# A change to a kernel

A Trainium2 kernel in Tile. Each change is traced through the code before it is run; then its result is given, and at the end why.

## The inputs

From the reference program:

~~~python
D_MODEL = 1024
BATCH = 1
SEQ = 512
DEPTH = 2
CHUNK = 64
N_META = 16
N_HEADS_A = 8
HEAD_DIM = 64
D_A = N_HEADS_A * HEAD_DIM
N_IDX_HEADS = 8
IDX_DIM = HEAD_DIM
TOPK_MAX = 256
POOL_WINDOWS = (2, 4, 8, 16)
N_POOL_GROUPS = len(POOL_WINDOWS)
D_B = D_MODEL // 2
POOL_GROUP_DIM = D_B // N_POOL_GROUPS
Q_BLOCK = 128
ROPE_THETA = 10000.0
EPS = 1e-6
NEG_INF = -1e30
IN_WIDTHS = (D_A, HEAD_DIM, HEAD_DIM, D_A, D_B, D_B, N_IDX_HEADS * IDX_DIM, IDX_DIM, N_IDX_HEADS, 2 * D_MODEL)
D_IN = sum(IN_WIDTHS)
kernel_name = 'hybrid_dsa_pool_gated_block'
_drawn_inputs = setup_inputs
def setup_inputs(seed: int = 0) -> dict:
    key = jax.random.key(seed)
    ks = jax.random.split(key, 12)
    def nrm(k, shape, scale):
        return scale * jax.random.normal(k, shape, jnp.float32)
    return {
        'x': nrm(ks[0], (BATCH, SEQ, D_MODEL), 1.0),
        'meta_tokens': nrm(ks[1], (N_META, D_MODEL), 1.0),
        'norm_gain': 1.0 + nrm(ks[2], (DEPTH, D_MODEL), 0.05),
        'w_in': nrm(ks[3], (DEPTH, D_MODEL, D_IN), D_MODEL ** -0.5),
        'q_norm_gain': 1.0 + nrm(ks[4], (DEPTH, HEAD_DIM), 0.05),
        'k_norm_gain': 1.0 + nrm(ks[5], (DEPTH, HEAD_DIM), 0.05),
        'pool_w': nrm(ks[6], (DEPTH, N_POOL_GROUPS, POOL_GROUP_DIM, POOL_GROUP_DIM), POOL_GROUP_DIM ** -0.5),
        'pool_b': nrm(ks[7], (DEPTH, D_B), 0.02),
        'pool_scale': 1.0 + nrm(ks[8], (DEPTH, D_B), 0.1),
        'w_branch_a': nrm(ks[9], (DEPTH, D_A, D_MODEL), D_A ** -0.5),
        'w_branch_b': nrm(ks[10], (DEPTH, D_B, D_MODEL), D_B ** -0.5),
        'w_out': nrm(ks[11], (DEPTH, D_MODEL, D_MODEL), D_MODEL ** -0.5),
    }
def setup_inputs(seed=0):
    import zlib
    import numpy as np
    out = dict(_drawn_inputs(seed))
    spreads = {}
    factors = {'q_norm_gain': 8.0, 'k_norm_gain': 8.0, 'pool_b': 6.016}
    for name, (base, spread) in spreads.items():
        noise = np.random.default_rng([zlib.crc32(name.encode()), seed]).standard_normal(out[name].shape)
        drawn = base * np.exp(spread * noise) if base else spread * noise
        out[name] = jnp.asarray(drawn.astype(out[name].dtype))
    for name, factor in factors.items():
        out[name] = (out[name] * factor).astype(out[name].dtype)
    return out
~~~

## The kernel

This version passes the check below. Parts that the changes do not touch are left out, as marked.

~~~python
from collections import deque
from contextlib import ExitStack, nullcontext
import concourse.bass as bass
import concourse.tile as tile
from concourse import mybir
from concourse._compat import with_exitstack
F32 = mybir.dt.float32
F32R = mybir.dt.float32r
AF = mybir.ActivationFunctionType
OP = mybir.AluOpType
AX = mybir.AxisListType
D = 1024
KT = D // 128
T = 528
NM = 16
# ... lines 16 to 22 left out
HB = 272
NCOL = 968
LB = 6
PB = 4
# ... lines 27 to 41 left out
LEAD = 5
# ... lines 43 to 47 left out
HOME = ({(0, 3): (0, 1), (1, 0): (2, 3), (1, 1): (4, 5), (1, 2): (6, 7)}, {(0, mi): (2 * mi, 2 * mi + 1) for mi in range(4)})
# ... lines 49 to 54 left out
class Metered:
    def __init__(self, engine, cost):
        self.engine, self.cost, self.us = engine, cost, 0.0
    def __getattr__(self, name):
        fn = getattr(self.engine, name)
        def call(*a, **k):
            self.us += self.cost(name, *a)
            return fn(*a, **k)
# ... lines 63 to 75 left out
def dve_cost(name, out, a=None, *rest):
# ... lines 77 to 80 left out
    return {"match_replace": 0.13, "tensor_tensor_reduce": 0.18}.get(name, 0.07) + n * each
@with_exitstack
def tile_block(ctx: ExitStack, tc: tile.TileContext, x, meta, w_in, pool_w, w_a, w_b, w_out, rows, hgain, c_tab, out):
    nc = tc.nc
    act, gp = nc.scalar, nc.gpsimd
    pe, dve = Metered(nc.tensor, pe_cost), Metered(nc.vector, dve_cost)
    one = ctx.enter_context(tc.tile_pool(name="one", bufs=1))
    wpool = ctx.enter_context(tc.tile_pool(name="wpool", bufs=2))
    tmp = ctx.enter_context(tc.tile_pool(name="tmp", bufs=2))
# ... lines 90 to 101 left out
    for l in range(2):
# ... lines 103 to 105 left out
        chunks.append([(wi[:, :, 2176:2432], 0)])
        plain.add(len(chunks))
        chunks.append([(wi[:, :, 512:640], 0), (wi[:, :, 2688:2816], 128)])
# ... lines 109 to 123 left out
    W = {"load": 0, "prep": 0, "use": 0}
# ... lines 125 to 130 left out
        raws[c] = [wpool.tile(shape, F32, tag="raw", name="raw", bufs=4) for s in range(2)]
# ... lines 132 to 146 left out
    prep_q = deque()
    hold = [10 ** 6]
    popped = [0]
    progress = {}
    def prep_one():
        popped[0] += 1
        prep_q.popleft()()
    def w_tile():
        return wpool.tile([128, 1024], F32R, tag="w", name="w", bufs=8)
    def w_prep_enqueue(casts_first=False, after=None):
# ... lines 157 to 165 left out
        if c in mixed:
            prep_q.extend(mixed_prep(c))
            return
        if c in joint:
            prep_q.extend(joint_prep(c))
# ... lines 171 to 195 left out
        def minus(s):
            t = split(1)
            act.activation(t, raws[c][s], AF.Copy, scale=-1.0)
            gp.dma_start(t, raws[c][s], accum_op=OP.add)
        def plus(s):
            t = split(0)
            act.copy(t, raws[c][s])
            if s == 1:
                del raws[c]
                w_load()
                with tc.issue_after(added[0]):
                    first_sum(c + 1)
        def highs():
            with tc.issue_after(after) if after else nullcontext():
                high(0)
                high(1)
        if casts_first:
            prep_q.extend((highs, lambda: low(0), lambda: low(1)))
        elif c in by_dma:
            prep_q.extend((lambda: minus(0), lambda: minus(1), lambda: plus(0)))
            if c in metas:
                prep_q.append(lambda: meta_queries(metas[c], raws[c]))
            prep_q.append(lambda: plus(1))
        else:
            prep_q.extend((lambda: high(0), second, lambda: low(1)))
    def joint_prep(c):
# ... lines 222 to 226 left out
        def place(p, which):
            if not two:
                two.append(one.tile([128, 2, 1024], F32R, tag="D", name="wj"))
                two.append(one.tile([128, KT * T], F32R, tag="C", name="KI"))
                KI[0] = two[1][:, :2 * T].rearrange("p (s t) -> p s t", s=2)
            if which == 0 and p < 2:
                t = two[0][:, p]
            elif which == 0 or p == 0:
                i = 2 * T + 1024 * (p - 2 if which == 0 else 2)
# ... lines 236 to 238 left out
            t = t[:, :2 * (256 + KV)].rearrange("p (k e) -> p k e", k=2)
            (his, los)[which].extend(t[:, k] for k in range(2))
            return t
        def high(p):
            t = place(p, 0)
            for e, r in parts(p, 0):
                with tc.issue_after(squared[0]) if squared[0] else nullcontext():
                    act.copy(t[:, :, e], r)
            return t
        def low(p):
            t = place(p, 1)
            for e, r in parts(p, 0):
                dve.tensor_sub(t[:, :, e], r, f(hi[p][:, :, e]))
            if p == 3:
                del raws[c]
                w_load()
        hi = {}
        def step(highs, lows):
            for p in highs:
                hi[p] = high(p)
# ... lines 259 to 265 stand in the diff
        if c in mixed:
            with tc.issue_after(summed[0]) if summed[0] else nullcontext():
                summed[0] = gp.dma_start(raws[c][0][:, 1], raws[c][0][:, 0], accum_op=OP.add).ins
    def mixed_prep(c):
        r0, r1 = raws[c]
        blk = {"a11": r0[:, 0], "a21": r0[:, 1], "a12": r1[:, 0], "a22": r1[:, 1]}
        src = {"a11": "a11", "a12": "a12", "a22": "a22", "s3": "a21", "s2": "s2", "s1": "a11", "s4": "a12"}
        ops = ready[c]
        soon = c <= len(chunks) - 2
        def hi(n):
            t = w_tile().rearrange("p (s k e) -> p s k e", s=2, k=4)
            ops[n] = t
            with marked():
                act.copy(t[:, 0], blk[src[n]])
        def lo(n):
            if n in SOFT.get(c - len(chunks) // 2, ()):
                with marked():
                    act.activation(ops[n][:, 1], blk[src[n]], AF.Copy, scale=-1.0)
                gp.dma_start(ops[n][:, 1], blk[src[n]], accum_op=OP.add)
            else:
# ... lines 286 to 290 left out
        def i1():
# ... lines 292 to 295 left out
            gp.dma_start(blk["a12"], blk["s2"], accum_op=OP.add)
# ... lines 297 to 319 left out
            w_load()
        def counted(fn):
            def item():
                fn()
                progress[c] += 1
            return item
        progress[c] = 0
        return [counted(fn) for fn in (i0, i1, i2, i3, i4, i5, i6, i7, i8)]
    def flush_prep():
        while prep_q:
            prep_one()
    def chunk(ahead=True):
        flush_prep()
        c = W["use"]
        W["use"] += 1
        if ahead:
            w_prep_enqueue()
        return ready.pop(c)
    pend = deque()
# ... lines 339 to 346 stand in the diff
                try:
                    next(fill[0])
                    break
                except StopIteration:
                    fill.popleft()
    credit = [0.0]
    sel = deque()
    spare, seen, share = [0.0], [0.0, 0.0], [FULL]
    trickle = deque()
    def half_done():
        for _ in range(2):
            if trickle:
                trickle.popleft()()
        credit[0] += rate[0] / 2
        n = int(credit[0])
        credit[0] -= n
        pump(n)
    def group_done():
        count[0] += 1
        due = [p for p in pend if p[0] <= count[0]]
        for p in due:
            pend.remove(p)
# ... lines 369 to 371 left out
        if prep_q and hold[0]:
# ... lines 373 to 377 left out
        while spare[0] > 0 and sel:
# ... lines 379 to 385 left out
    def flush():
        while pend:
            pend.popleft()[1]()
    def drain():
        while fill:
# ... lines 391 to 410 left out
        ps = bank("d")
# ... lines 412 to 415 left out
    first, kv = w_place(), w_place()
# ... lines 417 to 420 left out
    for s in range(2):
        w_fetch(first, s)
# ... lines 423 to 437 left out
    RES = [one.tile([128, KT, T], F32, tag="R", name="res")]
    dram = ctx.enter_context(tc.tile_pool(name="dram", bufs=1, space=bass.MemoryType.DRAM))
    KK = one.tile([128, 2, T], F32R, name="KK")
    KI = {}
# ... lines 442 to 454 left out
    def sheet(n, name):
        if n > HB:
            return tmp.tile([128, 544], F32, tag="L", name=name, bufs=LB)
        return tmp.tile([128, HB], F32, tag="tt", name=name, bufs=6)
    def tables(l, keys):
        if keys:
            gk = tmp.tile([128, 64], F32, tag="gk", name="gk", bufs=1)
            gp.tensor_scalar(gk, gains[:, 1, l], -0.125, None, op0=OP.mult)
        g = gk if keys else gains[:, 0, l]
        def bc(g):
            return g[:, None, :].to_broadcast([128, 5, 64])
        def sw(g):
            return g.rearrange("p (a d) -> p a d", a=2)[:, None, ::-1, :].to_broadcast([128, 5, 2, 32])
        s4 = stab.rearrange("p t (a d) -> p t a d", a=2)
        gp.tensor_tensor(Cg, ctab, bc(g), op=OP.mult)
        gp.tensor_tensor(Sg.rearrange("p t (a d) -> p t a d", a=2), s4, sw(g), op=OP.mult)
    def inv_rms(o, i, eng=gp, more=None):
# ... lines 472 to 476 left out
        return gp.tensor_tensor(o, o, half, op=OP.pow).ins
    hhi = one.tile([128, KT, T], F32R, name="hhi")
    hlo = one.tile([128, KT, T], F32R, name="hlo")
    H = hhi, hlo
    NF = [None]
    NM = []
    def norm_half(l, hf, rstd, lag=1, pool=(1, 3, 5, 7), warm_up=False):
        a, n = (0, HB) if hf == 0 else (HB, T - HB)
        rb = bank("a")
        for t in ((0, 1, 2) if hf == 0 else (3, 4)):
# ... lines 487 to 492 left out
        if hf == 0:
            NF[0] = [one.tile([128, 4, T], F32, tag=tag, name="nf") for tag in ("Ahi", "Alo")]
        nf = [NF[0][k // 4][:, k % 4, a:a + n] for k in range(KT)]
        for k in range(KT + lag):
# ... lines 497 to 501 left out
            if k >= lag:
                j = k - lag
                (gp if j in pool else dve).tensor_sub(hlo[:, j, a:a + n], nf[j], f(hhi[:, j, a:a + n]))
        return end.ins
# ... lines 506 to 511 left out
    def meta_sum(ps, n, then):
        part = tmp.tile([128, HB], F32, tag="tt", name="part", bufs=6)
        act.copy(part[:, :n], ps[:, :n])
        def add():
            total = bank("a")
            pe.matmul(total[:16, :n], fold[:, :16], part[:, :n], start=True, stop=True)
            then(total)
        later(add, 1)
    def meta_queries(g, raw):
        ps = bank("v")
        by_columns(ps, 256, [(lambda k: NM[k // 4][:, k % 4, :], lambda k: raw[k // 4][:, k % 4, :])])
        dst = qm[:, 4 * g:4 * g + 4, :]
        later(lambda: meta_sum(ps, 256, lambda total: q_post(0, total, True, dst, g)), 1)
    def tok_group(t, w, mid=None, e=256):
        s, m = TOK[t]
        ps = bank("d")
        for h in H:
# ... lines 529 to 532 left out
            if mid:
                mid(h is hlo)
# ... lines 535 to 541 left out
    def plain_trio(raw, mid):
# ... lines 543 to 546 left out
        mid()
# ... lines 548 to 550 left out
        ps = bank("v" if t == 4 else "d")
# ... lines 552 to 557 left out
        ps = bank("d")
# ... lines 559 to 570 left out
    def kv_post(l, t, ps, near=False):
# ... lines 572 to 578 left out
        t1 = tmp.tile([128, HB], F32, tag="tt", name="t1", bufs=6)
        t2 = tmp.tile([128, HB], F32, tag="tt", name="t2", bufs=6)
        v1 = t1[:m, :128].rearrange("p (g d) -> p g d", g=2)
        for g, (C, S) in enumerate(((Cg, Sg), (ctab, stab))):
            dve.tensor_tensor(v1[:, g], p2[:, g], C[:m, t], op=OP.mult)
            dve.tensor_tensor(t2[:m, 64 * g:64 * g + 64].rearrange("p (a d) -> p a d", a=2),
                              p2[:, g].rearrange("p (a d) -> p a d", a=2)[:, ::-1, :],
                              S[:m, t].rearrange("p (a d) -> p a d", a=2), op=OP.mult)
        if t:
            act.activation(V[:, t - 1, :], ps[:, 64:128], AF.Copy, scale=0.5)
            act.activation(wab[:, t - 1], ps[:, 192:200], AF.Abs, scale=IDX_SCALE)
            act.activation(wsg[:, t - 1], ps[:, 192:200], AF.Sign, scale=-1.0 if t == 1 else 1.0)
        else:
            act.activation(VM, ps[:m, 64:128], AF.Copy, scale=0.5)
            def meta_values():
                rp = bank("a")
                pe.matmul(rp[:, :64], repl, VM, start=True, stop=True)
                vs = tmp.tile([128, HB], F32R, tag="tt", name="vs", bufs=6)
                act.copy(vs[:, :64], rp[:, :64])
                dve.tensor_sub(vs[:, 64:128], rp[:, :64], f(vs[:, :64]))
                for hh in range(2):
                    dve.tensor_scalar(BV[:, hh], f(vs[:, :64]), hm4[:, hh:hh + 1], None, op0=OP.mult)
# ... lines 601 to 607 stand in the diff
        def second():
            dve.tensor_scalar(t1[:m, :64], t1[:m, :64], rk[:m], None, op0=OP.mult)
            act.copy(k4[:, :, 0], b1)
        def third():
            dve.tensor_sub(k4[:, :, 1], b1, f(k4[:, :, 0]))
        def trans():
            tp = bank("a", F32R)
            for j in range(4):
                pe.transpose(tp[:, j * 128:j * 128 + m], ks[:m, j, :], identr[:m, :m])
            t4 = f(tp).rearrange("p (g j c) -> p g j c", g=2, j=2)
            act.copy(KK[:, :, s:s + m], t4[:, 0, :, :m])
            act.copy(KI[0][:, :, s:s + m], t4[:, 1, :, :m])
        for fn, n in zip((second, third, trans), KVN[t] if near else (1, 2, 4)):
            later(fn, n)
    def q_post(t, ps, normed, dst, g=0, near=False):
        s, m = TOK[t]
        p3 = ps[:m, :256].rearrange("p (h d) -> p h d", h=4)
        t1 = tmp.tile([128, HB], F32, tag="tt", name="t1", bufs=6)
        t2 = tmp.tile([128, HB], F32, tag="tt", name="t2", bufs=6)
        v1 = t1[:m, :256].rearrange("p (h d) -> p h d", h=4)
        C, S = (Cg[:m, t], Sg[:m, t]) if normed else (ctab[:m, t], stab[:m, t])
        dve.tensor_tensor(v1, p3, C[:, None, :].to_broadcast([m, 4, 64]), op=OP.mult)
        dve.tensor_tensor(t2[:m, :256].rearrange("p (h a d) -> p h a d", h=4, a=2), swapped(ps[:m, :256], 4),
                          S.rearrange("p (a d) -> p a d", a=2)[:, None, :, :].to_broadcast([m, 4, 2, 32]), op=OP.mult)
        if normed:
            sq = tmp.tile([128, HB], F32, tag="tt", name="sq", bufs=6)
            act.activation(sq[:m, :256], ps[:m, :256], AF.Square, scale=HD ** -0.5)
            ss = small(4, "ss4")
            rq = small(4, "rq")
        def norms():
            dve.tensor_reduce(ss[:m], sq[:m, :256].rearrange("p (h d) -> p h d", h=4), axis=AX.X, op=OP.add)
            inv_rms(rq[:m] if t == 0 else RQ[:, t - 1, 4 * g:4 * g + 4], ss[:m], gp if l else dve)
        if normed and t == 0:
            norms()
        added[0] = gp.tensor_tensor(t1[:m, :256], t1[:m, :256], t2[:m, :256], op=OP.add).ins
        if normed or near:
            qs = tmp.tile([128, 544], F32R, tag="L", name="qs", bufs=LB)[:, :512].rearrange("p (h c) -> p h c", h=4)
        else:
            qs = tmp.tile([128, 4, 128], F32R, tag="P", name="qs", bufs=PB)
        def second():
            if normed and t == 0:
                dve.tensor_tensor(v1, v1, rq[:m, :, None].to_broadcast([m, 4, 64]), op=OP.mult)
            act.copy(qs[:m, :, 0:64], v1)
            if normed and t:
                norms()
        def third():
            dve.tensor_sub(qs[:m, :, 64:128], v1, f(qs[:m, :, 0:64]))
        def trans():
            tp = bank("a", F32R)
            for h in range(4):
                pe.transpose(tp[:, h * 128:h * 128 + m], qs[:m, h, :], identr[:m, :m])
            act.copy(dst, f(tp).rearrange("p (h c) -> p h c", h=4)[:, :, :m])
        later(second, 1)
        later(third, 1 if near else QN if normed else QI)
        later(trans, JT if near else QN + 1 + l if normed else QI + 1)
    SC = {}
    def index_steps(i, g, qS):
        n = NK[i]
        for hh in range(4):
# ... lines 667 to 675 left out
            later(lambda h=h, r=r: accumulate(i, h, r), 1)
            yield
    def accumulate(i, h, r):
# ... lines 679 to 684 left out
        if h == NH - 1:
# ... lines 686 to 689 left out
            if i % 2:
                sel.append(topk_steps([i - 1, i]))
    def topk_steps(tiles):
# ... lines 693 to 702 left out
        eng = dve if tiles[0] else gp
# ... lines 704 to 709 left out
    SIL = {}
    split_q = []
    def attention(ensure, later_rate, on):
        st, pvs, pms, turned = {}, {}, {}, []
        mid = iter(())
        def logits(u):
            i, j = divmod(u, 4)
            if j == 0:
                ensure(i)
                pms[i] = tmp.tile([128, NH, 16], F32, tag="pm", name="pm")
                if i == 0:
                    gp.tensor_scalar(NR, RQ, -1.0, None, op0=OP.mult)
            st[u] = []
            for hh in range(2):
                h = 2 * j + hh
                qS = QS[i, h // 4][:, h % 4, :]
                for pi, (o, w) in enumerate(KPARTS[i]):
# ... lines 727 to 729 left out
                    st[u].append((hh, pi, o, w, ps))
# ... lines 731 to 749 left out
        def scale(u):
# ... lines 751 to 755 left out
            for hh in range(2):
# ... lines 757 to 760 left out
                (gp if j < 3 else dve).tensor_scalar(pms[i][:, 2 * j + hh, :], L[hh][:, 0:16], rs[:, hh:hh + 1], None, op0=OP.mult)
            st[u] = L
        def turn(u):
# ... lines 764 to 766 left out
            for b0 in range(1, i + 2, 2):
# ... lines 768 to 775 left out
                pts.append((bs, pt))
# ... lines 777 to 786 left out
        def meta_split(i):
# ... lines 788 to 791 left out
            later(lambda: dve.tensor_sub(p4[:, :, 1], src, f(p4[:, :, 0])), 1)
# ... lines 793 to 802 left out
        def gated(i):
            s = TOK[i + 1][0]
            dst = SIL["a"][:, :, s:s + 128]
            dve.tensor_tensor(dst, pvs[i].rearrange("p (a c) -> p a c", a=4), dst, op=OP.mult)
            split_q.append((s, 128))
        for u in range(-1, 18):
            while u == 4 and not SIL["ready"]:
                yield
            mid = meta_attn(qm) if u == 6 and l == 0 else mid if u == 7 else iter(())
# ... lines 812 to 821 left out
            next(mid, None)
# ... lines 823 to 827 left out
            if 1 <= u <= 16:
                turned.append(u - 1)
                if u % 4 == 0 or (u > 8 and u % 2 == 0):
                    while turned:
# ... lines 832 to 836 left out
            next(mid, None)
# ... lines 838 to 842 left out
            next(mid, None)
            yield
    def meta_attn(qm):
        ps = bank("a")
# ... lines 847 to 868 left out
        dst = SIL["a"][:, :, 0:16]
        dve.tensor_tensor(dst, pv[:, :64].rearrange("p (a c) -> p a c", a=4), dst, op=OP.mult)
        split_q.append((0, 16))
        yield
    def sums_of_h(l, s0, n2):
        ts_ = one.tile([128, 2, 2, 4, T // 2], F32R, tag="R", name="hsum")
        c0, c1 = slice(s0, s0 + n2), slice(s0 + n2, s0 + 2 * n2)
        far = dram.tile([128, 2, 2, 2, n2], F32, name=f"far{l}")
        nf = NF[0]
        t1_ = []
        def sums(g):
# ... lines 880 to 885 left out
            act.copy(ts_[:, 1, 0, k, :n2], a1)
            act.copy(ts_[:, 0, 0, k, :n2], b1)
        def lows(g):
# ... lines 889 to 892 left out
            dve.tensor_sub(ts_[:, 1, 1, k, :n2], a1, f(ts_[:, 1, 0, k, :n2]))
            dve.tensor_sub(ts_[:, 0, 1, k, :n2], b1, f(ts_[:, 0, 0, k, :n2]))
        back = {}
        def fetch(w, g):
            if (w, g) == (0, 1):
                back[w, g] = [(slice(k, k + 1), sheet(n2, "hsheet")[:, None, :n2]) for k in (2, 3)]
            else:
                t = sheet(T, "hsheet")
                back[w, g] = [(slice(2 * g, 2 * g + 2), t[:, :2 * n2].rearrange("p (k c) -> p k c", k=2))]
            for k, t in back[w, g]:
                dma(t, far[:, w, g, k.start - 2 * g:k.stop - 2 * g])
        def high(w, g):
            if w == 0 and not t1_:
                t1_.append(one.tile([128, 2, 4, T // 2], F32R, tag="Alo", name="hsum1"))
            for k, t in back[w, g]:
                act.copy(H[0][:, k, c1] if w else t1_[0][:, 0, k, :n2], t)
        def low(w, g):
            for k, t in back.pop((w, g)):
                hi, lo = [H[s][:, k, c1] if w else t1_[0][:, s, k, :n2] for s in range(2)]
                dve.tensor_sub(lo, t, f(hi))
        early = deque([lambda: sums(0), lambda: lows(0), lambda: sums(1), lambda: lows(1)])
        late = deque([lambda: fetch(1, 0), lambda: fetch(1, 1), lambda: high(1, 0), lambda: low(1, 0),
                      lambda: high(1, 1), lambda: low(1, 1), lambda: fetch(0, 0), lambda: fetch(0, 1)])
        def last_sum():
            for g in range(2):
                high(0, g)
            for g in range(2):
                low(0, g)
        operands = {
            "a11": lambda s, k: H[s][:, k, c0],
            "a12": lambda s, k: H[s][:, 4 + k, c0],
            "s4": lambda s, k: H[s][:, 4 + k, c1],
            "s1": lambda s, k: t1_[0][:, s, k, :n2],
            "s2": lambda s, k: ts_[:, 0, s, k, :n2],
            "s3": lambda s, k: ts_[:, 1, s, k, :n2],
            "a22": lambda s, k: H[s][:, k, c1],
        }
# ... lines 930 to 936 stand in the diff
        w_prep_enqueue()
        bs = [bank("d") for _ in range(3)]
        U, S, X = (bs[i] for i in ROLES[r % 3])
        done = [0]
        def product(ps, name, start):
            while progress[c] <= NEEDS[name]:
                prep_one()
            B, wt = operands[name], ops[name]
            for k in range(4):
                for e, (x, y) in enumerate(((0, 0), (0, 1), (1, 0))):
                    pe.matmul(ps[:, :n2], wt[:, x, k], B(y, k), start=start and k == e == 0,
                              stop=k == 3 and e == 2, skip_group_check=True)
# ... lines 949 to 955 stand in the diff
            mark[0] = act.copy(o, ps[:, :n2]).ins
            return o
        product(U, "a11", True)
        p1 = out(U, "p1")
        end()
        product(X, "a12", True)
        end()
        product(U, "s2", False)
        u = out(U, "u2")
        total(0, 0, X, p1)
        end()
        product(S, "s1", True)
        p5 = out(S, "p5")
        end()
        if mid:
            mid()
        product(U, "s3", False)
        total(1, 1, U, p5)
        end()
        product(S, "s4", False)
        total(0, 1, S, u)
        end()
        product(U, "a22", False)
        direct(1, 0, U[:, :n2])
        end()
        ready.pop(c)
    def mix_gates(sa, zb, ta, s0, n2, operands, splits, alos):
        base = popped[0] - progress[W["use"]]
        for q in range(-2, 8):
            if q == -1:
                share[0] = FULL
            def gate(eh, t, src, in_sheet=False):
                j = 2 * q + eh
                sign = -1.0 if eh else 1.0
                cs = slice(s0 + t * n2, s0 + (t + 1) * n2)
                if q < 0:
                    th = sheet(n2, "th")[:, :n2]
                    act.activation(th, src, AF.Tanh, scale=0.5)
                    d = sa[:, j + 4, cs]
                    later(lambda: dve.scalar_tensor_tensor(d, th, sign, src, op0=OP.add, op1=OP.mult),
                          3 if in_sheet else 2)
                elif q < 4:
                    th = src if in_sheet else sheet(n2, "th")[:, :n2]
                    act.activation(th, src, AF.Tanh, scale=0.5 * sign)
                    d = zb[:, j, cs]
                    later(lambda: dve.scalar_tensor_tensor(d, th, 1.0, d, op0=OP.add, op1=OP.mult), 2)
                else:
                    act.activation(ta[j - KT][:, cs], src, AF.Tanh, scale=0.5 * sign)
            def total(eh, t, ps, part):
                cs = slice(s0 + t * n2, s0 + (t + 1) * n2)
                o = sa[:, 2 * q + eh + 4, cs] if q < 0 else sheet(n2, "c")[:, :n2]
                dve.tensor_tensor(o, ps[:, :n2], part, op=OP.add)
                gate(eh, t, o, True)
# ... lines 1009 to 1015 stand in the diff
    def sums_of_first(ta, n2):
        c0, c1 = slice(0, n2), slice(n2, 2 * n2)
        t1 = one.tile([128, 2, 4, n2], F32R, tag="D", name="osum1")
        own = {}
        def sums(ks, part):
            for k in ks:
                a0, a1, b0, b1 = ta[k][:, c0], ta[k][:, c1], ta[4 + k][:, c0], ta[4 + k][:, c1]
                if part == 0:
                    dve.tensor_tensor(a0, a0, a1, op=OP.subtract)
                    act.copy(t1[:, 0, k], a0)
                elif part == 1:
                    dve.tensor_tensor(a1, b1, a1, op=OP.subtract)
                elif part == 2:
                    dve.scalar_tensor_tensor(b1, b1, -1.0, a0, op0=OP.mult, op1=OP.subtract)
                else:
                    dve.scalar_tensor_tensor(b0, b1, -1.0, b0, op0=OP.mult, op1=OP.subtract)
        src = {2: lambda k: ta[4 + k][:, c1], 3: lambda k: ta[k][:, c1], 4: lambda k: ta[4 + k][:, c0]}
        def high(n, k):
            if n not in own:
                own[n] = one.tile([128, 2, 4, n2], F32R, tag={2: "Ahi", 3: "Alo", 4: "C"}[n], name=f"osum{n}")
            act.copy(own[n][:, 0, k], src[n](k))
            if n in OPOOL:
                act.activation(own[n][:, 1, k], f(own[n][:, 0, k]), AF.Copy, scale=-1.0)
                gp.dma_start(own[n][:, 1, k], src[n](k), accum_op=OP.add)
# ... lines 1040 to 1042 left out
        def low1(k):
            dve.tensor_sub(t1[:, 1, k], ta[k][:, c0], f(t1[:, 0, k]))
# ... lines 1045 to 1056 left out
        operands = {
# ... lines 1058 to 1060 left out
            "s1": lambda s, k: t1[:, s, k],
# ... lines 1062 to 1065 left out
        return sums, items, low1, operands
    def sums_of_merged(ta):
        c0, c1 = slice(16, 272), slice(272, 528)
        t1 = one.tile([128, 2, 4, 256], F32R, tag="D", name="osum1")
        t4 = []
        t2 = [tmp.tile([128, 4, 128], F32R, tag="P", name="osum2", bufs=PB).rearrange("p (s a) c -> p s (a c)", s=2)
# ... lines 1072 to 1074 left out
        def first(k):
            a0, a1 = ta[k][:, c0], ta[k][:, c1]
            dve.tensor_tensor(a0, a0, a1, op=OP.subtract)
            act.copy(t1[:, 0, k], a0)
            later(lambda: dve.tensor_sub(t1[:, 1, k], a0, f(t1[:, 0, k])), 1)
        def sums(k):
# ... lines 1081 to 1083 left out
            act.copy(t2[k][:, 0], b1)
            act.copy(t3[k][:, 0], a1)
        def lows(k):
            dve.tensor_sub(t2[k][:, 1], ta[4 + k][:, c1], f(t2[k][:, 0]))
# ... lines 1088 to 1091 left out
        def last_high(k):
            if not t4:
                t4.append(one.tile([128, 2, 4, 256], F32R, tag="C", name="osum4"))
# ... lines 1095 to 1097 left out
        operands = {
# ... lines 1099 to 1101 left out
            "s1": lambda s, k: t1[:, s, k],
            "s2": lambda s, k: t2[k][:, s],
# ... lines 1104 to 1106 left out
        return first, sums, lows, fourth, last_high, last_low, operands
    def turned_out(j, t):
# ... lines 1109 to 1112 left out
        ot = tmp.tile([128, HB], F32, tag="tt", name="ot", bufs=6)
# ... lines 1114 to 1116 left out
    def mix_out(operands):
        base = popped[0] - progress[W["use"]]
        for q in range(2):
            def add(eh, t, src):
# ... lines 1121 to 1123 left out
                later(lambda: turned_out(j, t), 2)
            def total(eh, t, ps, part):
# ... lines 1126 to 1128 left out
            group_of_products(q, base, 256, operands, total, add)
# ... lines 1130 to 1133 left out
    def x_half(hf, after=None):
        a, n = (0, HB) if hf == 0 else (HB, T - HB)
        ts_ = (0, 1, 2) if hf == 0 else (3, 4)
        raised, marks = None, []
        for t in ts_:
            s, m = TOK[t]
            src = mt if t == 0 else xt[:, t - 1, :]
            if t == 2:
# ... lines 1142 to 1144 left out
                squared = act.activation(junk[:m, :D // 2], src[:, D // 2:], AF.Square, scale=D ** -0.5,
                                         accum_out=ss1[:m]).ins
            else:
                with tc.issue_after(after) if after else nullcontext():
                    squared = act.activation(junk[:m], src, AF.Square, scale=D ** -0.5, accum_out=ss0[:m, t:t + 1]).ins
            marks.append(squared)
        for c in (slice(0, 2), slice(2, 3)) if hf == 0 else (slice(3, 5),):
            with tc.issue_after(raised) if raised else nullcontext():
                raised = inv_rms(rstd[:, c], ss0[:, c], more=ss1 if c.start == 2 else None)
        return marks
    def x_turned(tiles, squared):
        for t in tiles:
# ... lines 1157 to 1159 left out
            for k0 in range(0, KT, kk):
# ... lines 1161 to 1164 left out
                with tc.issue_after(squared):
# ... lines 1166 to 1172 left out
    for b in range(2):
        NM.append(tmp.tile([128, 4, 32], F32, tag="pm", name="nm"))
# ... lines 1175 to 1177 left out
    gp.tensor_tensor(hm4, hmask[:, 0:4], hmask[:, 4:8], op=OP.add)
    tables(0, True)
    hooks = {0: lambda: None}
    ends = []
    for l in range(2):
        full = [(0, 0, HB, 0), (1, HB, T - HB, 0)]
        halves = full if l == 0 else [(1, 16, T - 16, 0)]
        if l == 0:
            KI[0] = one.tile([128, 2, T], F32R, tag="C", name="KI")
        rate[0], share[0] = R_IDX, FULL
        def index_queries(t, g, w, mid=None, e=256):
            qi = tmp.tile([128, 4, 128], F32R, tag="B", name="qi", bufs=8)
            ps = tok_group(t, w, mid, e)
            later(lambda: q_post(t, ps, False, qi, near=e > 256), 1)
            if e > 256:
                later(lambda: kv_post(l, t, ps[:, 256:], True), 1)
            later(lambda: fill.append(index_steps(t - 1, g, qi)), JF if e > 256 else FI)
# ... lines 1195 to 1200 left out
        if l == 0:
            raised = x_half(1, halved)
            hooks[1] = lambda hf: x_turned((3 + hf,), raised[hf])
            for t in (1, 2):
                later(lambda t=t, ps=pss[t]: kv_post(l, t, ps), 1)
            later(lambda ps=pss[0]: meta_sum(ps, KV, lambda total: kv_post(l, 0, total)), 1)
            group_done()
        else:
            W["prep"] += 1
            for t in range(1, 5):
                mid = {4: lambda second: [prep_one() for _ in range(2)] if second else None,
                       2: lambda second: hooks[1](second)}.get(t)
                index_queries(t, 0, w, mid, 256 + KV)
# ... lines 1214 to 1218 left out
                if t == 1:
# ... lines 1220 to 1222 left out
                    later(lambda ps=ps: meta_sum(ps, KV, lambda total: kv_post(l, 0, total, True)), 1)
# ... lines 1224 to 1226 left out
        for what, t in (("q", 1), ("q", 2), ("k", 3), ("k", 4), ("q", 3), ("q", 4)) if l == 0 else ():
            if what == "k":
                ps = plain_group(t, raws[kv])
                later(lambda t=t, ps=ps: kv_post(l, t, ps), 1)
            else:
                index_queries(t, 0, w, hooks[1] if t == 1 else None)
                if (l, t) == (0, 1):
                    ends.append(norm_half(0, 1, rstd, LAG1))
            group_done()
            if (what, t) == ("q", 2):
                w_prep_enqueue(True, ends[0])
            if (what, t) == ("k", 4):
                del raws[kv]
                w_load()
        w = chunk()
        kept = dram.tile([128, KT, T], F32, name=f"kept{l}")
        for t in range(1, 5):
            index_queries(t, 1, w)
            for k in (2 * t - 2, 2 * t - 1):
                dma(kept[:, k, :], RES[0][:, k, :])
            group_done()
        s0, n2 = (0, T // 2) if l == 0 else (16, (T - 16) // 2)
        early, late, last_sum, operands = sums_of_h(l, s0, n2)
        def queries(g):
            w = chunk()
# ... lines 1252 to 1262 stand in the diff
            for mi in range(2):
                j = 2 * c + mi
                for hf, a, n, o in halves:
                    ps = dense(w, mi, a, n)
                    th = sheet(n, "th")
                    act.activation(th[:, :n], ps[:, :n], AF.Tanh, scale=0.5)
                    later(lambda th=th, ps=ps, j=j, a=a, n=n: dve.scalar_tensor_tensor(
                        sb[:, j, a:a + n], th[:, :n], 1.0, ps[:, :n], op0=OP.add, op1=OP.mult), 1)
                    group_done()
                    if hf and early:
                        early.popleft()()
        pw = tmp.tile([128, 4, 128], F32, tag="B", name="pw", bufs=8)
        nc.sync.dma_start(pw, pool_w[l].rearrange("g c d -> c g d"))
        mhi = one.tile([128, 4, T], F32R, tag="Ahi", name="mhi")
        mlo = one.tile([128, 4, T], F32R, tag="Alo", name="mlo")
        def finish(j, u, cur):
            dve.scalar_tensor_tensor(cur[:, 16:544], cur[:, 16:544], 1.0 / (2 << j), u[:, 16:544], op0=OP.mult,
                                     op1=OP.subtract)
        def mix(j, u, pj, l=l, pw=pw, sb=sb, mhi=mhi, mlo=mlo, halves=halves):
# ... lines 1282 to 1284 left out
            for hf, a, n, o in halves:
                ps = bank("a")
                pe.matmul(ps[:, :n], pw[:, j, :], pj[:, 16 + a:16 + a + n], start=True, stop=True)
                pss.append(ps)
            def second():
                for (hf, a, n, o), ps in zip(halves, pss):
# ... lines 1291 to 1293 left out
            def third():
                for hf, a, n, o in halves:
                    dve.scalar_tensor_tensor(mlo[:, j, a:a + n], sb[:, j, a:a + n], s, f(mhi[:, j, a:a + n]),
                                             op0=OP.mult, op1=OP.subtract)
            later(second, 1)
            later(third, 2)
        drain()
        for c in (1, 0):
            w = chunk()
            for mi in (1, 0):
                j = 2 * c + mi
                u = tmp.tile([128, 544], F32, tag="L", name="u", bufs=LB)
                gp.memset(u[:, 0:16], 0.0)
                for hf, a, n, o in full:
                    ps = dense(w, mi, a, n)
# ... lines 1309 to 1311 left out
                for e in range(j + 1):
# ... lines 1313 to 1315 left out
                    gp.tensor_tensor(nxt[:, lo_:544], cur[:, lo_:544], cur[:, lo_ - d:544 - d], op=OP.add)
                    other = cur if cur is not u else None
                    cur = nxt
                gp.tensor_tensor(cur[:, 16:32], cur[:, 16:32], rect[:, j, :], op=OP.mult)
                later(lambda j=j, u=u, cur=cur: finish(j, u, cur), UF + j // 2)
                later(lambda j=j, u=u, cur=cur: mix(j, u, cur), UF + 1 + l + j // 2)
        zb = one.tile([128, KT, T], F32, tag="C", name="zb")
# ... lines 1323 to 1325 left out
        sa = one.tile([128, 4, T], F32, tag="D", name="sila")
        SIL.update(a=sa, ready=False)
        def attend():
            def ensure(i):
                while len(sel) > (1 if i < 2 else 0):
# ... lines 1331 to 1337 left out
        late.appendleft(lambda: None)
        for c in range(2):
# ... lines 1340 to 1343 left out
            for mi in range(4):
                j = 4 * c + mi
                if l and j == KT - 1:
                    spare[0] -= 1.8
                for hf, a, n, o in halves:
                    ps = dense(w, mi, a, n, (mhi, mlo), 4)
                    act.copy(zb[:, j, a:a + n], ps[:, :n])
                    if late and (l == 1 or hf):
                        late.popleft()()
                    group_done() if hf else half_done()
        hold[0] = 10 ** 6
        last_sum()
        fill.append(attend())
        rate[0] = R_ATT[l][0]
        ahi = one.tile([128, 4, T], F32R, tag="Ahi", name="ahi")
        alo = one.tile([128, 4, T], F32R, tag="Alo", name="alo")
        alo_q = []
        def splits():
            while split_q:
                a, n = split_q.pop(0)
                act.copy(ahi[:, :, a:a + n], sa[:, :, a:a + n])
                alo_q.append((a, n))
        def alos(keep=0):
            while len(alo_q) > keep:
                a, n = alo_q.pop(0)
                dve.tensor_sub(alo[:, :, a:a + n], sa[:, :, a:a + n], f(ahi[:, :, a:a + n]))
        mix_gates(sa, zb, ta, s0, n2, operands, splits, alos)
        drain()
        splits()
        alos()
        flush()
        for c in range(2):
            w = chunk()
            if l == 0 and c:
# ... lines 1378 to 1386 stand in the diff
                    dve.tensor_add(d, d, zb[:, j, a:a + n])
                    act.copy(hhi[:, j, a:a + n], d)
                    if j < KT - 1:
                        pool_end = gp.tensor_sub(hlo[:, j, a:a + n], d, f(hhi[:, j, a:a + n]))
                        added[0] = pool_end.ins
                    else:
# ... lines 1393 to 1405 stand in the diff
        if l == 0:
            sq = tmp.tile([128, 544], F32, tag="L", name="sqs", bufs=LB)
            mm = one.tile([128, 5], F32, name="msq")
            dve.memset(mm, 1.0)
            def squares(j, cs, d):
                n = cs.stop - cs.start
                t = tmp.tile([128, HB], F32, tag="tt", name="tq", bufs=6)
                act.activation(t[:, :n], d, AF.Square, scale=D ** -0.5)
                gp.tensor_tensor(sq[:, cs], sq[:, cs], t[:, :n], op=OP.add)
            def out_group(w, mi, j, halves):
                for hf, a, n, o in halves:
                    ps = dense(w, mi, a, n, late="k" if j == hf == 0 else False)
                    d = RES[0][:, j, a:a + n]
                    dve.scalar_tensor_tensor(d, ps[:, :n], 0.5, d, op0=OP.mult, op1=OP.add)
                    if j == 0:
                        act.activation(sq[:, a:a + n], d, AF.Square, scale=D ** -0.5)
                    elif j < KT - 1:
                        t = tmp.tile([128, HB], F32, tag="tt", name="tq", bufs=6)
                        act.activation(t[:, :n], d, AF.Square, scale=D ** -0.5)
                        gp.tensor_tensor(sq[:, a:a + n], sq[:, a:a + n], t[:, :n], op=OP.add)
                    else:
                        t = last[hf] = tmp.tile([128, HB], F32, tag="tt", name="tl", bufs=6)
                        squared[0] = act.activation(t[:, :n], d, AF.Square, scale=D ** -0.5).ins
                    group_done()
            last = {}
            def stats(hf):
                sp = bank("a")
                for t in ((0, 1, 2) if hf == 0 else (3, 4)):
                    s, m = TOK[t]
                    o = s - hf * HB
                    pe.matmul(sp[:m, t:t + 1], sq[:, s:s + m], ones, start=True, stop=False)
                    pe.matmul(sp[:m, t:t + 1], last[hf][:, o:o + m], ones, start=False, stop=True)
                c = slice(0, 3) if hf == 0 else slice(3, 5)
                for m, cc in ((16, slice(0, 1)), (128, slice(1, 3))) if hf == 0 else ((128, c),):
# ... lines 1440 to 1443 left out
            for mi in range(2):
                out_group(w, mi, mi, halves)
            while trickle:
                trickle.popleft()()
            base = popped[0] - progress[W["use"]]
            for q in range(2):
                def add(eh, t, src):
                    j = 2 + 2 * q + eh
                    cs = slice(t * n2, (t + 1) * n2)
# ... lines 1453 to 1455 left out
                def total(eh, t, ps, part):
                    o = sheet(n2, "c")[:, :n2]
                    dve.tensor_tensor(o, ps[:, :n2], part, op=OP.add)
                    add(eh, t, o)
                group_of_products(q, base, n2, operands, total, add)
# ... lines 1461 to 1463 left out
            with tc.issue_after(mark[0]):
                tables(1, True)
            for hs in (halves[:1], halves[1:]):
                for mi in range(2):
                    out_group(w, mi, 6 + mi, hs)
# ... lines 1469 to 1471 left out
            hooks = {0: lambda: stats(1), 1: lambda hf: None if hf else norm_half(1, 1, mm, LAG3)}
        else:
            def rows(c, t, w, half=lambda: None):
# ... lines 1475 to 1478 left out
                rt = tmp.tile([128, HB], F32, tag="tt", name="rt", bufs=6)
                mark[0] = act.copy(rt[:, :256], tp[:, :256]).ins
# ... lines 1481 to 1490 left out
                ot = tmp.tile([128, HB], F32, tag="tt", name="ot", bufs=6)
# ... lines 1492 to 1494 left out
            for t in range(1, 5):
                first(t - 1)
                later(lambda k=t - 1: sums(k), 1)
                later(lambda k=t - 1: lows(k), 2)
# ... lines 1499 to 1502 left out
            later(lambda: [fourth(k) for k in range(4)], 1)
            later(lambda: [last_high(k) for k in (0, 1)], 1)
            later(lambda: [last_high(k) for k in (2, 3)], 2)
            later(lambda: [last_low(k) for k in (0, 1)], 3)
            later(lambda: [last_low(k) for k in (2, 3)], 4)
            mix_out(operands)
            rows(1, 4, w, flush)
_INS = ['x', 'meta_tokens', 'w_in', 'pool_w', 'w_branch_a', 'w_branch_b', 'w_out']
_OUT = (1, 512, 1024)
# ... lines 1512 to 1516 left out
def _tables():
    import numpy as np
    inv = np.array(_INV_FREQ, np.uint32).view(np.float32)
    ang = (np.arange(T, dtype=np.float32)[:, None] * inv[None, :]).astype(np.float64)
# ... lines 1521 to 1534 left out
def kernel(**inputs):
# ... lines 1536 to 1543 left out
    given += [("rows", np.concatenate(rows)), ("head_gains", np.concatenate(heads)), ("tables", _tables())]
    for name, a in given:
        arrays[f"in_{name}_dram"] = a
        args.append(nc.dram_tensor(f"in_{name}_dram", a.shape, mybir.dt.from_np(a.dtype), kind="ExternalInput").ap())
    args.append(nc.dram_tensor("out_0_dram", _OUT, F32, kind="ExternalOutput").ap())
# ... lines 1549 to 1552 left out
~~~

## The check

Each version is built for the chip and then run in the instruction-level simulator with its race detector on. The run must end, and the outputs must be finite and agree with the reference within bounds. A version can fail by a data race, a semaphore race, a deadlock, NaN or inf, wrong values, a read of memory that it has not written, or a refusal by the build. The simulator fills memory that was never written with NaN and refuses most reads of bytes that still belong to an earlier tile. Tile gives a tile its slot at its first write; tiles of one tag take their slots in the order in which the code first writes them, while other ready work may be reordered; a deadlock over slots is found when the kernel is built. The race detector takes semaphore waits and drains, with what follows from them, as order. Queue order serves between TensorE's matmuls and transposes, except in the row-tile case below; on another engine it does not order a compute instruction's write after an earlier compute instruction's read, whatever the distance. It also counts as data races, when nothing orders them, two engines on one PSUM bank and 32-partition quadrant, reads included; two matmuls from different row tiles of one tiling mode into one bank and quadrant; and two Pool instructions in which different Q7 cores both read or both write the same 16 partitions, the cores being counted from each operand's start partition. A wait on an engine's compute instruction covers its earlier compute instructions. Most reads of SBUF or PSUM bytes last written under another tensor's name are refused, padding included.

## Change 1, to the kernel above

~~~diff
--- before.py
+++ after.py
@@ -259,7 +259,7 @@
             for p in lows:
                 low(p)
         return [lambda a=a: step(*a) for a in JOINT]
-    added, mark, summed, squared = [None], [None], [None], [None]
+    added, mark, summed, squared, turned_in = [None], [None], [None], [None], [None]
     def marked():
         return tc.issue_after(mark[0]) if mark[0] else nullcontext()
     def first_sum(c):
@@ -339,8 +339,8 @@
     fill = deque()
     count = [0]
     rate = [1]
-    def later(fn, n=2):
-        pend.append((count[0] + n, fn))
+    def later(fn, n=2, first=False):
+        (pend.appendleft if first else pend.append)((count[0] + n, fn))
     def pump(n=1):
         for _ in range(n):
             while fill:
@@ -601,7 +601,7 @@
                     dve.scalar_tensor_tensor(BV[:, hh], f(vs[:, 64:128]), hm4[:, 2 + hh:3 + hh], f(BV[:, hh]),
                                              op0=OP.mult, op1=OP.add)
             later(meta_values, 3)
-        gp.tensor_tensor(t1[:m, :128], t1[:m, :128], t2[:m, :128], op=OP.add)
+        turned_in[0] = gp.tensor_tensor(t1[:m, :128], t1[:m, :128], t2[:m, :128], op=OP.add).ins
         ks = tmp.tile([128, 4, 128], F32R, tag="P", name="ks", bufs=PB)
         k4 = ks[:m].rearrange("p (g a) (b d) -> p g a b d", g=2, b=2)
         b1 = v1[:, :, None, :].to_broadcast([m, 2, 2, 64])
@@ -930,7 +930,7 @@
         return early, late, last_sum, operands
     ROLES = [(0, 1, 2), (2, 0, 1), (1, 2, 0)]
     NEEDS = {"a11": 2, "a12": 2, "s2": 4, "s1": 5, "s3": 6, "s4": 7, "a22": 8}
-    def group_of_products(r, base, n2, operands, total, direct, mid=None):
+    def group_of_products(r, base, n2, operands, total, direct, mid=None, last=False):
         c = W["use"]
         W["use"] += 1
         ops = ready[c]
@@ -949,7 +949,7 @@
         def end():
             done[0] += 1
             group_done()
-            while prep_q and (popped[0] < base + 9 * r + LEAD + done[0] * 9 // 7 or (mid and done[0] > 4)):
+            while prep_q and (popped[0] < base + 9 * r + LEAD + done[0] * 9 // 7 or (last and done[0] > 4)):
                 prep_one()
         def out(ps, name):
             o = sheet(n2, name)[:, :n2]
@@ -1009,7 +1009,7 @@
             if q >= 4:
                 for j in (2 * q - KT, 2 * q + 1 - KT):
                     ta[j] = tmp.tile([128, T], F32, tag="B", name="ta", bufs=8)
-            group_of_products(q + 2, base, n2, operands, total, gate, alos if q == 7 else None)
+            group_of_products(q + 2, base, n2, operands, total, gate, alos if q >= 6 else None, q == 7)
             splits()
             if q == -1:
                 later(lambda: SIL.update(ready=True), 4)
@@ -1252,11 +1252,12 @@
             for t in range(1, 5):
                 dst = QS[t - 1, g] = tmp.tile([128, 4, 128], F32R, tag="B", name="qq", bufs=8)
                 ps = tok_group(t, w)
-                later(lambda t=t, ps=ps, dst=dst: q_post(t, ps, True, dst, g), 1)
+                later(lambda t=t, ps=ps, dst=dst: q_post(t, ps, True, dst, g), 1, l == 1)
                 group_done()
         if l:
             credit[0], spare[0] = 0.6, CAP
-        tables(l, False)
+        with tc.issue_after(turned_in[0]):
+            tables(l, False)
         sb = one.tile([128, 4, T], F32, tag="D", name="silb")
         for c in range(2):
             w = chunk()
@@ -1378,9 +1379,12 @@
                 osums, oitems, low1, operands = sums_of_first(ta, n2)
             if l and c:
                 first, sums, lows, fourth, last_high, last_low, operands = sums_of_merged(ta)
-            for mi in range(4):
+            pieces = [(mi, h) for mi in range(4) for h in (halves if l == 0 else [(0, 16, HB - 16, 0), (1, HB, T - HB, 0)])]
+            if l and c == 0:
+                pieces[1:3] = pieces[2:0:-1]
+            for mi, (hf, a, n, o) in pieces:
                 j = 4 * c + mi
-                for hf, a, n, o in (halves if l == 0 else [(0, 16, HB - 16, 0), (1, HB, T - HB, 0)]):
+                if True:
                     ps = dense(w, mi, a, n, (ahi, alo), 4, True)
                     d = ta[j][:, a:a + n]
                     dve.scalar_tensor_tensor(d, d, 1.0, ps[:, :n], op0=OP.add, op1=OP.mult)
@@ -1393,13 +1397,13 @@
                         dve.tensor_sub(hlo[:, j, a:a + n], d, f(hhi[:, j, a:a + n]))
                     if hf:
                         group_done()
-                if l == 0 and c:
+                if l == 0 and c and hf:
                     for ks, part in OWHEN.get(mi, ()):
                         osums(ks, part)
                         if part == 0:
                             for k in ks:
                                 later(lambda k=k: low1(k), 1)
-                for k in HOME[l].get((c, mi), ()):
+                for k in HOME[l].get((c, mi), ()) if hf else ():
                     if k == 0:
                         RES[0] = one.tile([128, KT, T], F32, tag="R", name="res")
                     dma(RES[0][:, k, :], kept[:, k, :])
~~~

### Trace

1. Hunks in order.
 - `turned_in` is a new one-element list beside `added`.
 - `later` gains `first`, choosing `pend.appendleft`.
 - `kv_post` stores the `.ins` of its gpsimd add.
 - `group_of_products` gains `last`, which replaces `mid` in the prep-pacing test.
 - `mix_gates` passes `alos` as `mid` for q 6 and 7, and `last` for q 7. This touches tile `alo`, tag "Alo", `bufs=1`.
 - `queries` puts `q_post` at the front of `pend` in layer 1 (tag "tt", 6 slots; tag "L").
 - `tables(l, False)` is traced under `tc.issue_after(turned_in[0])` (`Cg`, `Sg`).
 - The branch-A dense loop is flattened into `pieces`; layer 1, c = 0 swaps two entries (PSUM banks, `ta`, `hhi`, `hlo`).

2. `turned_in`: can it be None, or name an instruction traced later? `kv_post` for t = 3 and 4 in layer 0 is queued with `later(..., 1)` and followed by `group_done()`, well before `tables(0, False)`. In layer 1 the value already exists, and each `index_queries(t, 0, w, mid, 256 + KV)` queues a fresh one. The edge therefore points at an already traced Pool instruction, and the block's instructions are `gp.tensor_tensor` on the same engine. That is a backward NoSync edge and, slot waits apart, cannot form a cycle. `gp` is the plain engine, and `.ins` on its result is the form used by `added[0]`.

3. Does the edge remove any order on `Cg`/`Sg`? It only adds one. The reads in `kv_post` (`C[:m, t]`, `S[:m, t]`) and the writes in `tables` are on tracked tiles, so the write-after-read waits stay generated. `tables` stays in the same place in the code.

4. `first`: with count = n, `later(q_post, 1, True)` puts `(n+1, fn)` leftmost; the next line is `group_done()`, which sets count to n+1. `due` is a list taken in `pend` order, so `q_post(t)` now runs ahead of the older due items rather than after them. `l == 1` is evaluated at the call, and `t`, `ps`, `dst` are bound as defaults. `pend.remove(p)` compares tuples, and each closure is distinct. `second`, `third` and `trans` are still appended at the right. Nothing is lost or run twice.

5. Does `q_post(t)` read something an overtaken item was to write? It reads `ps` (its own bank), `Cg` and `Sg`; it writes fresh `t1`, `t2`, `sq`. `RQ[:, t - 1, ...]` is written in `norms`, called from `second` for t ≥ 1, which has not moved to the front. The overtaken items are the earlier t's `second`/`third`/`trans` and other delayed steps; those printed touch their own tiles. `added[0]` still names an already traced Pool instruction. Values are unchanged.

6. Slots of "tt" after this move. Trips t = 1, 2 take three tiles each: six. At t = 3, three more are wanted before `second(2)` is traced. The `t2` tiles are free after their Pool adds. `sq(1)` is freed by `norms` in `second(1)`, already traced. `t1(1)` and `t1(2)` wait for `third`, and `sq(2)` for `second(2)`. That is three held, three free. At t = 4, the possible holders are `t1` of 1 to 3 and `sq(3)`, and `third`/`second` need no further "tt" slot: they write `qs`, tag "L". `QN` is left out, so whether those steps come before the first write is not seen. No printed "tt" request stands between them and completion, so the reorder likely makes no ring by itself.

7. `mid` at q = 6. `mid()` comes after `product(S, "s1", True)` of that group and calls `alos()`, which runs `dve.tensor_sub(alo[:, :, a:a + n], ...)`. `alo` has tag "Alo", one slot. The preceding tile of that tag is `hsum1` (`t1_`), and `"s1": lambda s, k: t1_[0][:, s, k, :n2]` is read again in the group at q = 7. Formerly the first write stood after the last such read. Now, if `alo_q` is non-empty at q = 6, it stands one group ahead of it. Does that corrupt `hsum1`? The slot is given at the first write, and the release of `hsum1` depends on all its accessors, the q = 7 matmuls included. The subtraction therefore waits, and the bytes are not overwritten.

8. Does the wait become a deadlock? The ring would need the q = 7 "s1" product to depend on the waiting subtraction. Its inputs are `t1_`, already complete from `last_sum`; the weight operands from `mixed_prep` (tags "w"/"raw"); and bank "d", freed by `total`/`out` of earlier products or by `direct`. None reads `alo`: its reader is `dense(w, mi, a, n, (ahi, alo), 4, True)` after `mix_gates`. The sheets and `th` are of tags "tt" and "L", and `ta` of "B"; none requires "Alo". Other ready DVE work (`total`, the gate steps, weight lows) may be ordered ahead of the waiting subtraction. The next "Alo" tile after `alo` comes after the dense phase.

9. Reads held by that waiting subtraction: `sa[:, :, a:a+n]` and `ahi[:, :, a:a+n]`. Later `gated(i)` writes and `splits` copies go to other token columns, each 16 or 128 wide, so true dependences do not join. Were they tracked as overlapping spans, `gated` could wait for q = 7's "s1"; that product takes bank "d" and still does not read `sa`. Bank allocation is partly left out, so this remains the one spot not fully seen.

10. Coverage of `alo`: `alo_q` is emptied by popping at q 6 and q 7, then by the final `splits()`, `alos()`. Each piece enters `alo_q` only after its `act.copy(ahi...)`. All 528 columns (16 and four times 128) are subtracted before the dense reads, for each layer as before.

11. `last` preserves the pacing: previously `mid` was set only at q = 7, and `(last and done[0] > 4)` is true for exactly the same group. At q = 6 the prep condition is as it was. `mix_out` and the layer-0 products pass neither, giving `last=False`.

12. `pieces`, layer 0: eight entries in the former order, mi 0 with halves 0, 1, then mi 1, and so on. `if l == 0 and c and hf` and `HOME ... if hf` run once per mi, after its second half, as the old dedented lines did.

13. `pieces`, layer 1, c = 0: `pieces[2:0:-1]` is entries 2, 1, so the order is (0,h0), (1,h0), (0,h1), (1,h1), then mi 2, 3 unchanged. Every (mi, half) occurs once. `j = 4 * c + mi` is recomputed each time, and `d`, `zb`, `hhi`, `hlo` slices are disjoint by j and half. `first`/`sums` on `ta` are called later. `RES` is replaced at (0,h1), still before its k = 1 load and every other k. Three bank requests in a row are each emptied by their own `scalar_tensor_tensor`, so no bank waits on a later piece.

14. Weighing: values and coverage are unchanged, and no untracked access is introduced. The riskiest new access is the q = 6 write of `alo` into the slot `hsum1` still holds. It closes because nothing before `dense(w, mi, a, n, (ahi, alo), 4, True)` reads `alo`, so the q = 7 product can go first. The residual risk is a slot deadlock at build through left-out bank code. The forecast is a pass.

Verdict before the run: it passes the check (chance of passing: 71 in 100).

### Result

The version deadlocked.

~~~text
DeadlockException: Deadlock detected!
Tile res_4812 (needed by I-4813, InstDMACopy from kernel.py::1409) is waiting for a slot of tag 'R' of pool 'one' (bufs=1); all of that tag's slots are held by hsum_889.
Tile alo_2577 (needed by I-4469, InstTensorTensor from kernel.py::62) is waiting for a slot of tag 'Alo' of pool 'one' (bufs=1); all of that tag's slots are held by hsum1_2569.
Tile raw_4602 (needed by I-4604, InstDMACopy from kernel.py::141) is waiting for a slot of tag 'raw' (without tag= or offset=, a tile's tag is its name) of pool 'wpool' (bufs=4); all of that tag's slots are held by raw_4217, raw_4218, raw_4461, raw_4462.
If the tiles on a line above must be live at the same time, raise bufs= for their tag or give some of them another tag.
  line 1553, in kernel: with tile.TileContext(nc) as tc:
~~~

## Trying a fix

Steps 7 and 8 found this wait of `alo_2577` on `hsum1_2569` in the one-slot tag "Alo" and dismissed it. `alos if q >= 6 else None` set it off; `res_4812` and `raw_4602` likely stall behind it. A repair must keep the first write of `alo` after the q = 7 "s1" reads.

~~~diff
--- before.py
+++ after.py
@@ -1010,5 +1010,5 @@
                 for j in (2 * q - KT, 2 * q + 1 - KT):
                     ta[j] = tmp.tile([128, T], F32, tag="B", name="ta", bufs=8)
-            group_of_products(q + 2, base, n2, operands, total, gate, alos if q >= 6 else None, q == 7)
+            group_of_products(q + 2, base, n2, operands, total, gate, alos if q == 7 else None, q == 7)
             splits()
             if q == -1:
~~~

With `mid` passed only at q = 7, the first subtraction into `alo` again follows the last product that reads `hsum1`, so the one slot can be released before it is wanted. Popping from `alo_q` still covers every piece. The new `last` argument, the reordered `q_post`, the Pool edge and `pieces` stay. The remaining risk is a second slot ring or race from the moved `q_post` or the swapped pieces, which this deadlock could have hidden. Chance of passing: 86 in 100.

The patched version passed the check.

The run confirms that bringing the first write of `alo` back to q = 7 removes the deadlock; the patched version was not run on a chip. The patch cures the fault and gives up one part of the change, the subtractions at q = 6. With that gone, `last` selects the same group that `mid` does. The moved `q_post`, the Pool edge and `pieces` passed together, and none of them was tested alone. The try's "must" is too strict: the message also names more `bufs=` or another tag, and with a slot of its own `alo` would not wait for `hsum1`, if SBUF has the room. That was not tried.

## Why change 1 failed

The first write of a tile in a one-slot tag waits for every access to the tag's previous tile, here the "s1" reads of the q = 7 group. Nothing that those reads need may stand behind the waiting write. Before the change, `mid` was given only at q = 7 and called after `product(S, "s1", True)`, so every such read was already traced.

At q = 6 the q = 7 product is still to come, and it most likely needs VectorE work traced after the held subtraction. For example, `total(1, 1, U, p5)` of q = 6, a `dve.tensor_tensor`, must read bank `U` before the same group's `product(U, "a22", False)` writes it again. If the held subtraction stands ahead of such work on VectorE, neither side moves. This closing edge is likely; the message does not print it.

On a chip. The build stops while the instructions are being ordered, so no program exists and nothing reaches a chip.

The trace in hindsight. Step 8 went wrong, though step 7 had the right pair. Step 8 cleared it with "Other ready DVE work (`total`, the gate steps, weight lows) may be ordered ahead of the waiting subtraction". That "may" was taken as a guarantee.

Step 8 itself listed bank "d" as "freed by `total`/`out` of earlier products", and `total` runs on `dve`, the engine of the held write. Asking whether q = 7's "s1" reads `alo` was too narrow. The question was whether anything it needs stands behind the held write on VectorE.

Step 14 repeated the false closure and placed the residual risk in bank code. The message does not show whether step 9's tracked column spans played a part.

Step 10 is false for layer 1, though harmless. `meta_attn(qm)` runs only `if u == 6 and l == 0`, so the 16-column piece is queued in layer 0 alone. Layer 1 subtracts the 512 columns from 16 on, which are all that its dense pieces read.

To carry over. When a change moves the first write of a tile, in a tag whose slots are all held, ahead of a read of the tile whose slot it needs, follow what that read needs. If any of it is later work on the engine of the waiting write, do not count on reordering to break the ring.
